# A change to a kernel

A Trainium2 kernel in raw Bass. Each change is traced through the code before it is run; then its result is given, and at the end why.

## The inputs

From the reference program:

~~~python
D_MODEL = 1024
BATCH = 1
SEQ = 1024
DEPTH = 2
GRID_W = 64
Q_BLOCK = 128
HEAD_DIM = 64
EPS = 1e-6
ROPE_THETA = 10000.0
A_HEADS = 8
A_KV_HEADS = 2
A_GROUPS = A_HEADS // A_KV_HEADS
A_Q = A_HEADS * HEAD_DIM
A_KV = A_KV_HEADS * HEAD_DIM
A_OUT = A_Q
B_HEADS = 8
B_NOPE = 64
B_ROPE = 32
B_V = 64
B_Q_LORA = 256
B_KV_LORA = 128
B_OUT = B_HEADS * B_V
C_HEADS = 16
C_KV_HEADS = 4
C_GROUPS = C_HEADS // C_KV_HEADS
C_Q = C_HEADS * HEAD_DIM
C_KV = C_KV_HEADS * HEAD_DIM
WINDOW = 128
EVEN_IN = A_Q + 2 * A_KV + A_OUT + B_Q_LORA + B_KV_LORA + B_ROPE + B_OUT
EVEN_MIX = A_OUT + B_OUT
ODD_IN = C_Q + 2 * C_KV + C_Q
ODD_MIX = C_Q
N_EVEN = (DEPTH + 1) // 2
N_ODD = DEPTH // 2
DEPTH_2 = 1
CHUNK = 64
D_MIX = D_MODEL
D_LRU = D_MIX // 2
LRU_BLOCKS = 8
LRU_BLOCK = D_LRU // LRU_BLOCKS
CONV_WIDTH = 4
LRU_C = 8.0
GLA_HEADS = 4
GLA_DV = (D_MIX - D_LRU) // GLA_HEADS
GLA_DK = GLA_DV // 2
GLA_K = GLA_HEADS * GLA_DK
GLA_V = GLA_HEADS * GLA_DV
GATE_RANK = 16
GATE_TAU = 16.0
def setup_inputs(seed=0):
    out = dict(first_inputs(seed))
    for name, value in second_inputs(seed + 1).items():
        if name != "x":
            out[name + "_2"] = value
    return out
def setup_inputs(seed=0):
    import zlib
    import numpy as np
    out = dict(_drawn_inputs(seed))
    spreads = {}
    factors = {'norm_w': 8.0,
     'a_q_norm': 8.0,
     'a_k_norm': 8.0,
     'b_q_lora_norm': 8.0,
     'b_kv_lora_norm': 8.0,
     'c_sink': 8.0,
     'norm1_2': 2.899,
     'lru_ba_2': 36.326,
     'lru_bi_2': 32.542,
     'gla_b_alpha_2': 8.0,
     'gla_norm_2': 6.818,
     'norm2_2': 4.29,
     'final_norm_2': 7.767,
     'conv_b_2': 3.217}
    for name, (base, spread) in spreads.items():
        noise = np.random.default_rng([zlib.crc32(name.encode()), seed]).standard_normal(out[name].shape)
        drawn = base * np.exp(spread * noise) if base else spread * noise
        out[name] = __import__('jax').numpy.asarray(drawn.astype(out[name].dtype))
    for name, factor in factors.items():
        out[name] = (out[name] * factor).astype(out[name].dtype)
    return out
~~~

## The kernel

This version passes the check below. Parts that the changes do not touch are left out, as marked.

~~~python
from contextlib import ExitStack
import numpy as np
import concourse.bass as bass
from concourse import mybir
F32 = mybir.dt.float32
F32R = mybir.dt.float32r
ALU = mybir.AluOpType
ACT = mybir.ActivationFunctionType
AX_X = mybir.AxisListType.X
P = 128
SEQ = 1024
DM = 1024
# ... lines 13 to 15 left out
HD = 64
# ... lines 17 to 55 left out
    at = angles(tok, B_ROPE)
# ... lines 57 to 65 left out
    at, where = 0, {}
# ... lines 67 to 70 left out
class Signal:
    def __init__(self, sem, known):
        self.sem, self.known, self.n, self.values = sem, known, 0, {}
    def up(self, *key, by=1):
        self.n += by
        self.values[key] = self.n
        return self.sem, by
    def landed(self, *key):
        return self.up(*key, by=16)
    def at(self, *key):
        return self.sem, (1 if self.known is None else self.known[key])
    def all_so_far(self):
        return self.sem, self.n
    def steps(self, *names):
        return [Step(self, name) for name in names]
# ... lines 86 to 88 left out
    def up(self, *key):
        return self.chain.up(self.name, *key)
    def at(self, *key):
        return self.chain.at(self.name, *key)
def rows(i, n=P):
    return slice(i * n, (i + 1) * n)
def halves(h):
    return slice(h * HALF, (h + 1) * HALF)
def build(nc, d, where, known):
# ... lines 98 to 100 left out
    def signal(name):
        signals[name] = Signal(ctx.enter_context(nc.semaphore(name)), known[name] if known else None)
        return signals[name]
    BASE = 16512
    def place(name, kb, shape, dt=F32):
        return nc.alloc_sbuf_tensor_at(name, shape, dt, offset=BASE + int(kb * 1024))
# ... lines 107 to 109 left out
    ps = ctx.enter_context(nc.psum_tensor("ps", [P, 8, HALF], F32))
# ... lines 111 to 134 left out
    MIX = place("MIX", 79.5, [P, DT, SEQ])
# ... lines 136 to 162 left out
    w_high, w_low, w_used = signal("w_high"), signal("w_low"), signal("w_used")
# ... lines 164 to 172 left out
    def act_high(t):
# ... lines 174 to 178 left out
        if user >= 0:
            act.wait_ge(*w_used.at(user))
        act.activation(high[:, :, :], raw[:, :, :], ACT.Copy).then_inc(*w_high.up(t))
# ... lines 182 to 185 left out
    def pe_feature(t, k, high, low):
# ... lines 187 to 196 left out
        if k == w.kt - 1:
            last.then_inc(*w_used.up(t))
# ... lines 199 to 214 left out
    def act_evict(t, dst, func=ACT.Copy, scale=1.0):
        act.wait_ge(*w_used.at(t))
        act.activation(dst, pair(2 * (t % 2), slice(0, tiles[t].m)), func, scale=scale).then_inc(*ev_act.up(t))
    even_in, odd_in, second_in = d["even_w_in"][0], d["odd_w_in"][0], d["w_in_2"][0]
    EVEN_LAT = [tile(cols(even_in, E_CQ + i * P)) for i in range(3)]
    EVEN_V = tile(cols(even_in, E_V))
    EVEN_KR = tile(cols(even_in, E_KR, B_ROPE), m=B_ROPE)
    QK_ORDER = (4, 0, 1, 2, 3)
    EVEN_QK = [tile(cols(even_in, E_Q + i * P)) for i in QK_ORDER]
    EVEN_GATES = [tile(cols(even_in, c0 + i * P)) for i in range(4) for c0 in (E_GA, E_GB)]
    EVEN_PROJ = EVEN_LAT + [EVEN_V, EVEN_KR] + EVEN_QK + EVEN_GATES
# ... lines 226 to 299 left out
    def dve_spread(n, rc, at=FIRST, spot=None):
# ... lines 301 to 305 left out
    def pe_spread(n, at=FIRST, spot=None, bank=6):
# ... lines 307 to 334 left out
    def act_split_mix(n, mix):
        for f in range(DT):
            act.activation(HH[:, f, :], mix(f), ACT.Copy).then_inc(*m_high.up(n, f))
    def dve_split_mix(n, mix):
        for f in range(DT):
            dve.wait_ge(*m_high.at(n, f))
            dve.tensor_tensor(HL[:, f, :], mix(f), HH[:, f, :].bitcast(F32), ALU.subtract).then_inc(*m_low.up(n, f))
    def dve_last_residual(t, gate=None, at=FIRST):
        f = DT - 1
        dve.wait_ge(*w_used.at(t))
# ... lines 345 to 347 left out
    def dve_residual(t, f, gate=None, at=FIRST):
        dve.wait_ge(*w_used.at(t))
# ... lines 350 to 473 left out
    def act_start():
# ... lines 475 to 483 left out
        for f in range(DT):
            act.wait_ge(*x_turned.at(f))
            act.activation(X[:, f, :], pair(2 * (f % 2)), ACT.Copy).then_inc(*x_copied.up(f))
# ... lines 487 to 545 left out
    def act_modulate():
        act.wait_ge(*mod_made.at(0, "gain"))
        for f in range(DT):
# ... lines 549 to 557 left out
            act.activation(HH[:, f, :], T1[:, f % 2, :], ACT.Copy).then_inc(*n_high.up(0, f))
# ... lines 559 to 571 left out
    rope_mm, rope_turned = signal("rope_pe").steps("mm", "turned")
    rope_copied, rope_sr = signal("rope_act").steps("copied", "sr")
    rope_ms, rope_rc, rope_spread, rope_parts, rope_added, rope_done = signal("rope_dve").steps(
        "ms", "rc", "spread", "parts", "added", "done")
    va_turned, va_copied, krs_high, krs_low = signal("va_turned"), signal("va_copied"), signal("krs_high"), signal("krs_low")
    lat_summed, lat_turned = signal("lat_pe").steps("summed", "turned")
    lat_copied, lat_sr, lat_high = signal("lat_act").steps("copied", "sr", "high")
    lat_ms, lat_rc, lat_spread, lat_scaled, lat_low = signal("lat_dve").steps("ms", "rc", "spread", "scaled", "low")
# ... lines 580 to 584 left out
    def sp_even_proj():
        sp_weights(EVEN_PROJ[0])
        sp_weights(EVEN_PROJ[1])
        sp_weights(EVEN_PROJ[2])
        sp.wait_ge(*x_copied.at(DT - 1))
        sp.dma_start(d["spill"], X[:, :, :]).then_inc(*x_spilled.landed(0))
        for j, t in enumerate(EVEN_PROJ):
            if 0 < j < len(EVEN_PROJ) - 2:
# ... lines 593 to 601 left out
            for n in MOD_ROWS.get(j, ()):
                sp_mod_rows(n)
    def act_rope_copy(t, r, gain, rows_=slice(0, P), square=True, G=None):
        g = (G if G is not None else RG0)[rows_, (r + 1) % 2, :]
        act.wait_ge(*w_used.at(t))
        if not square:
            act.activation(g, pair(2 * (t % 2), rows_), ACT.Copy, scale=gain).then_inc(*ev_act.up(t))
            return
        act.activation(g, pair(2 * (t % 2), rows_), ACT.Copy, scale=gain).then_inc(*rope_copied.up(r))
# ... lines 611 to 658 left out
    def pe_even_proj():
# ... lines 660 to 671 left out
        pe_two_tiles(EVEN_PROJ[0], EVEN_PROJ[1], HH, HL, lambda k: n_low.at(0, k))
        for j, t in enumerate(EVEN_PROJ):
# ... lines 674 to 697 left out
    def act_latent(c):
        t = EVEN_LAT[c]
        act.wait_ge(*w_used.at(t))
        act.activation(LAT[:, c, :], pair(2 * (t % 2)), ACT.Copy).then_inc(*lat_copied.up(c))
# ... lines 702 to 706 left out
    def act_latent_highs():
        for j, hi in enumerate((CQH[:, 0, :], CQH[:, 1, :], CKH[:, 0, :])):
            act.wait_ge(*lat_scaled.at(j))
            act.activation(hi, LAT[:, j, :], ACT.Copy).then_inc(*lat_high.up(j))
    def act_even_proj():
        act_two_tiles(EVEN_PROJ[0])
        act_modulate()
        act.wait_ge(*qk_gains.at())
        for j, t in enumerate(EVEN_PROJ):
            if j == 0:
                act_high(t + 2)
            elif 1 < j < len(EVEN_PROJ) - 1:
# ... lines 719 to 725 left out
            elif j == 12:
                act.activation(KRS[0:32, :], KRR[0:32, :], ACT.Copy).then_inc(*krs_high.up(0))
                act.activation(KRS[32:64, :], KRR[0:32, :], ACT.Copy).then_inc(*krs_high.up(1))
            elif j == 16:
                act_a_key(1)
            elif j == 17:
                act.wait_ge(*mk_summed.at(3))
                act_a_key(0)
                act_query(A, 0, 0)
                act_query(A, 0, 1)
            if j < 3:
                if j == 0:
                    act.wait_ge(*x_spilled.at(0))
                act_latent(j)
            elif j == 3:
                act_evict(t, VFA[:, :])
            elif j == 4:
                act_rope_copy(t, KR, 1.0, slice(0, B_ROPE), square=False)
            elif j < 10:
                r = j - 5
                if r:
                    act.wait_ge(*rope_added.at(r - 2))
                act_rope_copy(t, r, QKG[:, QK_ORDER[r]:QK_ORDER[r] + 1])
            else:
                i = j - 10
                act.wait_ge(*(rope_added.at(3) if i < 2 else rope_done.at(4)))
                act_evict(t, MIX[:, i // 2 + 4 * (i % 2), :], ACT.Silu)
    def pool_even_proj():
        for t in EVEN_PROJ:
            pool_low(t)
    def dve_latent_sums():
        dve.wait_ge(*lat_summed.at(1))
        dve.tensor_copy(S1[:, :], ps[:, 5, 0:TT]).then_inc(*lat_ms.up("second"))
        dve.wait_ge(*lat_ms.at("second"))
        dve.tensor_tensor(S1[:, :], ps[:, 4, 0:TT], S1[:, :], ALU.add).then_inc(*lat_ms.up("both"))
        dve.wait_ge(*lat_ms.at("both"))
        dve.tensor_scalar(SML[:, 0, 0, :], S1[:, :], 1.0 / B_QL, EPS, ALU.mult, ALU.add).then_inc(*lat_ms.up(0))
        dve.wait_ge(*lat_summed.at(2))
        dve.tensor_scalar(SML[:, 1, 0, :], ps[:, 6, 0:TT], 1.0 / B_KVL, EPS, ALU.mult, ALU.add).then_inc(*lat_ms.up(1))
        for n in range(2):
            dve.wait_ge(*lat_sr.at(n))
            dve.reciprocal(SML[:, n, 2, :], SML[:, n, 1, :]).then_inc(*lat_rc.up(n))
            dve.wait_ge(*lat_rc.at(n))
            dve.tensor_copy(WDL[:, n, :].rearrange("p (t n) -> p t n", t=TT),
                            SML[:, n, 2, :].unsqueeze(2).to_broadcast([P, TT, P])).then_inc(*lat_spread.up(n))
    def dve_latents():
        for j, (hi, lo, gain) in enumerate(((CQH[:, 0, :], CQL[:, 0, :], col["q_lora"][:, 0:1]),
                                            (CQH[:, 1, :], CQL[:, 1, :], col["q_lora"][:, 1:2]),
                                            (CKH[:, 0, :], CKL[:, 0, :], col["kv_lora"][:, 0:1]))):
            dve.wait_ge(*lat_turned.at(j // 2))
            dve.wait_ge(*lat_copied.at(j))
            dve.scalar_tensor_tensor(LAT[:, j, :], LAT[:, j, :], gain, pair(4 + 2 * (j // 2)), ALU.mult,
                                     ALU.mult).then_inc(*lat_scaled.up(j))
        for j, (hi, lo) in enumerate(((CQH[:, 0, :], CQL[:, 0, :]), (CQH[:, 1, :], CQL[:, 1, :]), (CKH[:, 0, :], CKL[:, 0, :]))):
            dve.wait_ge(*lat_high.at(j))
            dve.tensor_tensor(lo, LAT[:, j, :], hi.bitcast(F32), ALU.subtract).then_inc(*lat_low.up(j))
    def dve_even_proj():
        dve_modulate()
        dve.tensor_scalar(QKG[:, 0:4], col["a_q_norm"].to_broadcast([P, 4]), HD ** -0.5, None, ALU.mult)
        dve.tensor_copy(QKG[:, 4:5], col["a_k_norm"]).then_inc(*qk_gains.up())
        dve_latent_sums()
        dve_latents()
        dve.wait_ge(*rope_mm.at(KR))
        dve_rope_add(KR, KRR[0:B_ROPE, :], COSB, SINB, slice(0, B_ROPE))
        dve.wait_ge(*va_turned.at())
        dve.tensor_copy(VA[:, :, :].rearrange("p t n -> p (t n)"), pair(4)).then_inc(*va_copied.up())
        for j in range(6, len(EVEN_PROJ)):
            r = j - 7
            if 1 <= r < 6:
                dve_rope_scale(r - 1)
            if 0 <= r < 5:
                dve.wait_ge(*rope_mm.at(r))
                dve_rope_norm(r)
                dve.wait_ge(*rope_added.at(r - 1))
                dve_rope_add(r, QKA[:, QK_ORDER[r], :], COSA, SINA)
            if j == 13:
                for i in range(2):
                    dve.wait_ge(*krs_high.at(i))
                    dve.tensor_tensor(KRS[64 + 32 * i:96 + 32 * i, :], KRR[0:32, :], KRS[0:32, :].bitcast(F32),
                                      ALU.subtract).then_inc(*krs_low.up(i))
            for n in MOD_ROWS.get(j, ()):
                if n and n % DT == 0:
                    dve_mod_part(n // DT - 1)
                dve_mod_rows(n)
        dve_mod_part(3)
        dve_a_key(1)
        dve_a_key(0)
        for piece in range(2):
# ... lines 814 to 826 stand in the diff
    def pool_in_turn():
        pool.wait_ge(*pool_made.all_so_far())
    N = A_HEADS * TT
    def two(name, first, second, shape):
        return [place(f"{name}{i}", kb, shape, F32R) for i, kb in enumerate((first, second))]
    class Dense:
        pass
    A = Dense()
    A.QD1, A.QD2 = two("A_QD1", 3, 192, [P, SEQ]), two("A_QD2", 7, 196, [P, SEQ])
    A.VS = two("A_VS", 75, 200, [P, TT, P])
    A.KS = two("A_KS", 11, 31, [P, SEQ])
    A.OT, A.O2 = place("A_OT", 188, [P, 2, 2 * P]), place("A_O2", 190, [P, 2, 2 * P])
# ... lines 839 to 845 stand in the diff
    A.passes = lambda h: ((A.QD1[h % 2], A.KS[h // 4]), (A.QD2[h % 2], A.KS[h // 4]))
    A.v_of = lambda h: h // 4
    A.v_first = lambda h: h % 4 == 0
    A.values = lambda h: VA[:, :, rows(h // 4, HD)]
    B = Dense()
    QN, KN, QR = place("QN", 143.5, [P, 4, SEQ]), place("KN", 159.5, [P, 4, SEQ]), place("QR", 175.5, [P, 2, SEQ])
    VB = place("VB", 47, [P, TT, B_HEADS * HD])
    B.QD1, B.QD2 = two("B_QD1", 3, 15, [P, SEQ]), two("B_QD2", 7, 19, [P, SEQ])
    B.VS = two("B_VS", 35, 39, [P, TT, P])
    B.KS, B.QRS = two("B_KS", 11, 23, [P, SEQ]), two("B_QRS", 31, 27, [P, SEQ])
    B.OT, B.O2 = place("B_OT", 43, [P, 2, 2 * P]), place("B_O2", 45, [P, 2, 2 * P])
# ... lines 857 to 863 stand in the diff
    B.passes = lambda h: ((B.QD1[h % 2], B.KS[h % 2]), (B.QD2[h % 2], B.KS[h % 2]), (B.QRS[h % 2], KRS))
    B.v_of = lambda h: h % 2
    B.v_first = lambda h: True
    B.values = lambda h: VB[:, :, rows(h, HD)]
    def rope_parts_of(h):
        a = 32 * (h % 4)
        return a, (a + 64) % P, (a + 32) % P, (a + 96) % P
# ... lines 871 to 889 stand in the diff
            eng.wait_ge(*k_high.at(g, h))
            eng.tensor_tensor(D.KS[h % 2][HD - base:2 * HD - base, :], KN[base:base + HD, h // 2, :],
                              D.KS[h % 2][base:base + HD, :].bitcast(F32), ALU.subtract).then_inc(*k_low.up(g, h))
        else:
            src, parts = QR[rows(h % 4, 32), h // 4, :], rope_parts_of(h)
            at = parts[piece - 1]
            eng.wait_ge(*r_high.at(g, h, 1))
            eng.tensor_tensor(D.QRS[h % 2][at:at + 32, :], src, D.QRS[h % 2][parts[0]:parts[0] + 32, :].bitcast(F32),
                              ALU.subtract).then_inc(*r_low.up(g, h, piece - 3))
    def pool_values(D, h):
        g, v = D.tag, D.VS[D.v_of(h)]
        if g == "B" and h >= 2:
            pool.wait_ge(*pv_done.at(g, 4 * (h - 2) + 3))
        if h:
            pool_in_turn()
        pool.tensor_copy(v[:, :, 0:HD], D.values(h)).then_inc(*v_high.up(g, h))
        pool.wait_ge(*v_high.at(g, h))
        pool.tensor_tensor(v[:, :, HD:P], D.values(h), v[:, :, 0:HD].bitcast(F32), ALU.subtract).then_inc(*v_low.up(g, h))
    def pe_dense(D):
        g = D.tag
        for s in range(N + 4):
            if s < N:
                h, q, b = s // 8, s % 8, 2 * (s % 2)
                if q == 0:
                    q_low, k_low, r_low = lows(h)
                    pe.wait_ge(*q_low.at(g, h, 1))
                    if g == "B":
                        pe.wait_ge(*k_low.at(g, h))
                        pe.wait_ge(*r_low.at(g, h, 1))
                if s >= 2:
                    pe.wait_ge(*e_done.at(g, s - 2))
                passes = D.passes(h)
                for n, (qs, ks) in enumerate(passes):
                    for j in range(2):
                        last = pe.matmul(ps[:, b + j, :], qs[:, rows(q)], ks[:, halves(j)], start=(n == 0),
                                         stop=(n == len(passes) - 1))
                last.then_inc(*s_done.up(g, s))
            if 2 <= s < N + 2:
                p = s - 2
                pe.wait_ge(*e_done.at(g, p))
                for j in range(2):
                    if p >= 1:
                        pe.wait_ge(*l_out.at(g, p - 1, j))
                    for k in range(4):
                        last = pe.transpose(ps[:, 4 + j, rows(k)], D.PR[:, p % 3, rows(4 * j + k)], IDENT[:, :])
                    last.then_inc(*t_done.up(g, p, j))
            if s >= 4:
                p = s - 3 - s % 2
                pg, h = p // 2, p // 8
                if s % 2 == 0:
                    pe.wait_ge(*l_out.at(g, p, 1))
                    if p % 8 == 1 and D.v_first(h):
                        pe.wait_ge(*v_low.at(g, h))
                    if pg >= 2:
                        pe.wait_ge(*o2_done.at(g, pg - 2))
                for k in range(4 * (s % 2), 4 * (s % 2) + 4):
                    for n, pt in enumerate((D.PTH, D.PTL)):
                        last = pe.matmul(ps[:, 6 + pg % 2, 0:2 * P], D.VS[D.v_of(h)][:, k, :], pt[pg % 2][:, k, :],
                                         start=(k == 0 and n == 0), stop=(k == TT - 1 and n == 1))
                if s % 2 == 1:
                    pe.wait_ge(*ri_wide.at(g, pg))
                    for k in range(2):
                        last = pe.transpose(ps[0:HD, 6 + pg % 2, rows(2 + k)], D.RID[:, k, :], IDENT[:, :])
                    last.then_inc(*pv_done.up(g, pg))
    def dve_dense(D):
        g = D.tag
        for s in range(N + 6):
            if s < N:
                dve.wait_ge(*s_done.at(g, s))
                dve.tensor_reduce(NM[:, s % 4:s % 4 + 1], pair(2 * (s % 2)), AX_X, ALU.max, negate=True).then_inc(
                    *m_done.up(g, s))
            if 2 <= s < N + 2:
                p = s - 2
                if p >= 4 and p % 2 == 0:
                    dve.wait_ge(*pv_done.at(g, p // 2 - 2))
                for j in range(2):
                    dve.wait_ge(*h_out.at(g, p, j))
                    at = (slice(0, P), slice(4 * j, 4 * j + 4), rows(p % 2))
                    dve.tensor_tensor(D.PTL[p // 2 % 2][at], ps[:, 4 + j, :].rearrange("p (k n) -> p k n", k=4),
                                      D.PTH[p // 2 % 2][at].bitcast(F32), ALU.subtract).then_inc(*l_out.up(g, p, j))
            if 3 <= s < N + 2 and s % 2 == 1:
                pg = (s - 3) // 2
                c = slice(2 * (pg % 2), 2 * (pg % 2) + 2)
                dve.wait_ge(*e_done.at(g, 2 * pg + 1))
                if pg >= 2:
                    dve.wait_ge(*ri_wide.at(g, pg - 2))
                dve.reciprocal(RI[:, c], RS[:, c]).then_inc(*ri_done.up(g, pg))
            if s >= 7 and s % 2 == 1:
# ... lines 978 to 986 stand in the diff
                dve.tensor_tensor(D.O2[o, pg % 2, :], ps[0:HD, 6 + pg % 2, 0:2 * P], D.OT[o, pg % 2, :],
                                  ALU.add).then_inc(*o2_done.up(g, pg))
    def act_dense(D, beside=None):
        g = D.tag
        for s in range(N + 6):
            c = slice(s % 4, s % 4 + 1)
            if 2 <= s < N + 2:
                p = s - 2
                if p >= 4 and p % 2 == 0:
                    act.wait_ge(*pv_done.at(g, p // 2 - 2))
                for j in range(2):
                    act.wait_ge(*t_done.at(g, p, j))
                    act.activation(D.PTH[p // 2 % 2][:, 4 * j:4 * j + 4, rows(p % 2)],
                                   ps[:, 4 + j, :].rearrange("p (k n) -> p k n", k=4), ACT.Copy).then_inc(*h_out.up(g, p, j))
            if s < N:
                act.wait_ge(*m_done.at(g, s))
                if s >= 3:
                    act.wait_ge(*t_done.at(g, s - 3, 1))
                act.activation(D.PR[:, s % 3, :], pair(2 * (s % 2)), ACT.Exp, bias=NM[:, c],
                               accum_out=RS[:, c]).then_inc(*e_done.up(g, s))
# ... lines 1007 to 1020 stand in the diff
    def pool_dense(D, beside=None):
        g = D.tag
        pool_values(D, 0)
        for s in range(N + 6):
            if 3 <= s < N + 2 and s % 2 == 1:
                pg = (s - 3) // 2
                pool.wait_ge(*ri_done.at(g, pg))
                if pg:
                    pool.wait_ge(*pv_done.at(g, pg - 1))
                pool_in_turn()
                pool.tensor_copy(D.RID[:, :, :], RI[:, 2 * (pg % 2):2 * (pg % 2) + 2].unsqueeze(2).to_broadcast(
                    [P, 2, HD])).then_inc(*ri_wide.up(g, pg))
            if s >= 7 and s % 2 == 1:
                pg = (s - 6) // 2
# ... lines 1035 to 1051 stand in the diff
    UV, UVH, UVL = (place("UV", 204, [P, B_HEADS * HD]), place("UVH", 44.5, [P, B_HEADS * HD], F32R),
                    place("UVL", 204, [P, B_HEADS * HD], F32R))
    uv_in, uv_high, uv_low, vb_done, vb_copied = (signal("uv_in"), signal("uv_high"), signal("uv_low"), signal("vb_done"),
                                                  signal("vb_copied"))
    def act_a_key(g):
        act.wait_ge(*rope_done.at(0))
        if g:
            act.wait_ge(*krs_low.at(1))
        act.activation(A.KS[g][rows(g, HD), :], QKA[rows(g, HD), 4, :], ACT.Copy).then_inc(*k_high.up("A", g))
    def dve_a_key(g):
        dve.wait_ge(*k_high.at("A", g))
        dve.tensor_tensor(A.KS[g][rows(1 - g, HD), :], QKA[rows(g, HD), 4, :], A.KS[g][rows(g, HD), :].bitcast(F32),
                          ALU.subtract).then_inc(*first_lows[1].up("A", g))
    def act_attention_a():
        def beside(s):
            if s in (16, 18):
                act_high(B_PROJ[(s - 16) // 2])
            elif s == 20:
                act.wait_ge(*uv_in.at())
                act.activation(UVH[:, :], UV[:, :], ACT.Copy).then_inc(*uv_high.up())
        act_dense(A, beside)
    def dve_attention_a():
        dve_dense(A)
    def pe_attention_a():
        pe.wait_ge(*first_lows[1].at("A", 0))
        pe.wait_ge(*ev_act.at(EVEN_PROJ[-1]))
        pe_dense(A)
    def pool_attention_a():
        pool.wait_ge(*va_copied.at())
        def beside(s):
            if s in (18, 20):
                t = B_PROJ[(s - 18) // 2]
                pool_in_turn()
                pool_low(t)
                pool.wait_ge(*w_low.at(t))
            elif s == 22:
                pool.wait_ge(*uv_high.at())
                pool_in_turn()
                pool.tensor_tensor(UVL[:, :], UV[:, :], UVH[:, :].bitcast(F32), ALU.subtract).then_inc(*uv_low.up())
                pool.wait_ge(*uv_low.at())
        pool_dense(A, beside)
    BG, BT2 = place("BG", 63, [P, 2, SEQ]), place("BT2", 196, [P, SEQ])
    B_SCALE = (B_NOPE + B_ROPE) ** -0.5
    VB_AFTER = 4
    def sp_b_proj():
        for t in B_PROJ[:2]:
            sp_weights(t)
        sp.wait_ge(*w_used.at(EVEN_PROJ[-1]))
        sp.dma_start(UV[:, :], d["b_w_uv"][0].rearrange("c h e -> c (h e)")).then_inc(*uv_in.landed())
        for t in B_PROJ[2:]:
            sp_weights(t)
    def pe_b_values(t):
        if t >= 2:
            pe.wait_ge(*vb_copied.at(t - 2))
        else:
            pe.wait_ge(*l_out.at("A", N - 1, t))
        for n, (c, w) in enumerate(((CKH, UVH), (CKL, UVH), (CKH, UVL))):
            last = pe.matmul(ps[:, 4 + t % 2, :], c[:, 0, rows(t)], w[:, :], start=(n == 0), stop=(n == 2))
        last.then_inc(*vb_done.up(t))
    def pe_b_proj():
        pe.wait_ge(*e_done.at("A", N - 1))
        pe.wait_ge(*uv_low.at())
        for i, t in enumerate(B_PROJ):
            high, low = (CKH, CKL) if B_PARTS[i][0] == "k" else (CQH, CQL)
            pe_tile(t, high, low)
            if 3 <= i < 5:
                r = i - 3
                if r == 0:
                    pe.wait_ge(*o2_done.at("A", N // 2 - 1))
                else:
                    pe.wait_ge(*rope_parts.at("B0", 0))
                pe_rope_swap(B_PROJ[2 + r], r, SWAPB, G=BG).then_inc(*rope_mm.up(f"B{r}"))
            if VB_AFTER <= i < VB_AFTER + 4:
                pe_b_values(2 * (i - VB_AFTER))
                pe_b_values(2 * (i - VB_AFTER) + 1)
    def act_b_proj():
        for i, t in enumerate(B_PROJ):
            part, n = B_PARTS[i]
            if 1 <= i < len(B_PROJ) - 1:
                act_high(t + 1)
            if part == "n":
                act_evict(t, QN[:, n, :], scale=B_SCALE)
            elif part == "r":
                act_rope_copy(t, n, B_SCALE, square=False, G=BG)
            else:
                act_evict(t, KN[:, n, :])
            if i == 2:
                act_query(B, 0, 0)
                act_query(B, 0, 1)
            elif i == 3:
                act_query(B, 0, 2)
            if VB_AFTER <= i < VB_AFTER + 4:
                for v in range(2 * (i - VB_AFTER), 2 * (i - VB_AFTER) + 2):
                    act.wait_ge(*vb_done.at(v))
                    act.activation(VB[:, v, :], ps[:, 4 + v % 2, :], ACT.Copy).then_inc(*vb_copied.up(v))
            if i == 7:
                act.wait_ge(*rope_added.at("B0"))
                act.wait_ge(*mixed.at("A", N // 2 - 1))
                act_query(B, 0, 3)
                act_query(B, 0, 4)
    def pool_b_proj():
        pool_in_turn()
        for t in B_PROJ[2:]:
            pool_low(t)
    def dve_b_proj():
        for piece in range(3):
            rest_query(dve, B, 0, piece)
        for r in range(2):
            g, dst = BG[:, (r + 1) % 2, :], QR[:, r, :]
            dve.wait_ge(*rope_mm.at(f"B{r}"))
            if r:
                dve.wait_ge(*rope_added.at("B0"))
# ... lines 1164 to 1167 left out
        for piece in (3, 4):
            rest_query(dve, B, 0, piece)
# ... lines 1170 to 1180 left out
    def pool_attention_b():
        pool.wait_ge(*vb_copied.at(TT - 1))
        pool.wait_ge(*w_used.at(B_PROJ[-1]))
        def beside(s):
            if s == 18:
                pool_in_turn()
# ... lines 1187 to 1189 left out
    def sp_even_out():
        sp.wait_ge(*rope_added.at("B1"))
        sp_weights(EVEN_OUT[0])
        sp.wait_ge(*mixed.at("B", N // 2 - 1))
# ... lines 1194 to 1207 left out
    def act_even_out():
        act.wait_ge(*mixed.at("B", N // 2 - 1))
        act_split_mix(0, lambda f: MIX[:, f, :])
        act_out_tiles(EVEN_OUT, 1)
        act_root(1)
    def pool_even_out():
        pool_in_turn()
        for t in EVEN_OUT[1:]:
            pool_low(t)
    def dve_even_out():
        dve.wait_ge(*mixed.at("B", N // 2 - 1))
        dve_split_mix(0, lambda f: MIX[:, f, :])
# ... lines 1220 to 1236 left out
    def mix_of(f):
        return GATE67[:, 25 * (f - 6), :] if f >= 6 else MIX[:, f, :]
    def mix_pair(i, n):
        return GATE67[:, 0:26:25, rows(n)] if i == C_KV - 1 else MIX[:, 2 * i:2 * i + 2, rows(n)]
# ... lines 1241 to 1262 left out
    def act_odd_proj():
# ... lines 1264 to 1268 left out
        def evict(i, t):
# ... lines 1270 to 1275 left out
            else:
# ... lines 1277 to 1280 left out
                if i == 19:
                    act.wait_ge(*w_used.at(t))
# ... lines 1283 to 1354 left out
    c_biased, c_low, c_inverse, c_gated, c_added, c_key_low0, c_query_low0, c_sinks = signal("c_dve").steps(
        "biased", "low", "inverse", "gated", "added", "key_low0", "query_low0", "sinks")
    c_raised, c_high, c_moved, c_key_high, c_query_high, c_sink = signal("c_act").steps(
        "raised", "high", "moved", "key_high", "query_high", "sink")
    c_pool = signal("c_pool")
    c_mixed, c_wide, c_bias, c_v_high, c_values, c_key_low, c_query_low = c_pool.steps(
        "mixed", "wide", "bias", "v_high", "values", "key_low", "query_low")
# ... lines 1362 to 1492 left out
    def act_c_keys(i):
        base = (i % 2) * HD
        for r in range(2):
            act.activation(C_KH[rows(r, HD), i, :], KC[base:base + HD, i // 2, :], ACT.Copy).then_inc(*c_key_high.up(i, r))
    def act_c_query(t):
# ... lines 1498 to 1501 left out
        act.activation(C_QH[t % 4][:, :], QC[:, t, :], ACT.Copy).then_inc(*c_query_high.up(t))
    def act_c_sinks(i):
# ... lines 1504 to 1506 left out
        act.activation(C_SB[:, :, WIN:WIN + 1], NSINK[:, 4 * i:4 * i + 4].unsqueeze(2), ACT.Copy).then_inc(*c_sink.up(i))
# ... lines 1508 to 1516 left out
    def act_c_high(u):
# ... lines 1518 to 1521 left out
        act.activation(high, turned, ACT.Copy).then_inc(*c_high.up(u))
    def act_c_move(g):
        act.wait_ge(*c_summed.at(g))
        act.activation(C_OT[0:HD, :], ps[HD:P, 6, :], ACT.Copy).then_inc(*c_moved.up(g))
    def act_attention_c():
        act.wait_ge(*w_used.at(ODD_PROJ[-1]))
# ... lines 1528 to 1580 left out
    def pool_c_mix(g):
        i, n = g // TT, g % TT
        mix = mix_pair(i, n)
        pool.wait_ge(*c_added.at(g))
        c_pool_in_turn()
        pool.tensor_tensor(mix, C_O2[g % 2][:, :].rearrange("p (t n) -> p t n", t=2),
                           C_G[:, g % 2, :].rearrange("p (t n) -> p t n", t=2), ALU.mult).then_inc(*c_mixed.up(g))
    def pool_attention_c():
        pool.wait_ge(*w_used.at(ODD_PROJ[-1]))
# ... lines 1590 to 1694 left out
    lru_r, lru_i, lru_e, lru_th, lru_rt = signal("lru_act").steps("r", "i", "e", "th", "rt")
    lru_conv, lru_ix, lru_sq, lru_x, lru_h = signal("lru_dve").steps("conv", "ix", "sq", "x", "h")
    gla_mm, kd_turned, v_turned, state_mm = signal("gla_pe").steps("mm", "kd_turned", "v_turned", "state_mm")
    gla_z, gla_abs, gla_exp, gla_ln, gla_dec, gla_decay, v_copied = signal("gla_act").steps(
        "z", "abs", "exp", "ln", "dec", "decay", "v_copied")
    gla_lg, gla_bc, gla_left, gla_kd, kd_copied, state = signal("gla_dve").steps(
        "lg", "bc", "left", "kd", "kd_copied", "state")
    o_mm, o_sums, o_turned = signal("o_pe").steps("mm", "sums", "turned")
    o_sq, o_sr = signal("o_act").steps("sq", "sr")
    o_moved, o_ms, o_rc, o_spread, o_done, gate_mixed = signal("o_dve").steps("moved", "ms", "rc", "spread", "done", "mixed")
# ... lines 1705 to 1848 left out
    def act_values(f):
        act.wait_ge(*v_turned.at(f))
        act.activation(VT[:, :, rows(f)], pair(4 + 2 * (f % 2)).rearrange("p (t n) -> p t n", t=TT),
                       ACT.Copy).then_inc(*v_copied.up(f))
# ... lines 1853 to 1860 left out
    def act_mix_high(f):
        act.wait_ge(*gate_mixed.at(f))
        act.activation(HM[:, f, :], MIX[:, f, :], ACT.Copy).then_inc(*m_high.up(2, f))
    def act_scale():
        act.wait_ge(*spread_turned.at(2))
        act.activation(SCALE, pair(4), ACT.Copy).then_inc(*scale_copied.up())
# ... lines 1867 to 1944 left out
    def dve_scan(t):
# ... lines 1946 to 1948 left out
        dve.tensor_tensor_scan(MIX[:, t, :], AG[:, :], IG[:, :], 0.0, ALU.mult, ALU.add).then_inc(*lru_h.up(t))
# ... lines 1950 to 1978 left out
    def dve_output_move(hd):
        dve.wait_ge(*o_sq.at(hd))
        dve.tensor_scalar(MIX[:, 4 + hd, :], pair(4 + 2 * (hd % 2)), col["gla_norm"], None, ALU.mult).then_inc(*o_moved.up(hd))
# ... lines 1982 to 1990 left out
    def dve_output_scale(hd):
        dve.wait_ge(*o_turned.at(hd))
        dve.tensor_tensor(MIX[:, 4 + hd, :], MIX[:, 4 + hd, :], pair(4 + 2 * (hd % 2)), ALU.mult).then_inc(*o_done.up(hd))
    def dve_mix(f):
# ... lines 1995 to 1999 left out
        dve.tensor_tensor(MIX[:, f, :], MIX[:, f, :], GATE[:, (f + 13) % 2, :], ALU.mult).then_inc(*gate_mixed.up(f))
        dve.wait_ge(*m_high.at(2, f))
        dve.tensor_tensor(LM[:, f, :], MIX[:, f, :], HM[:, f, :].bitcast(F32), ALU.subtract).then_inc(*m_low.up(2, f))
# ... lines 2003 to 2046 left out
    def sp_second_out():
        sp_weights(S_OUT[0])
        sp_weights(S_OUT[1])
        sp.wait_ge(*w_used.at(S_PROJ[-1]))
# ... lines 2051 to 2067 left out
        act_out_tiles(S_OUT, 3, more, at=LAST)
# ... lines 2069 to 2084 left out
        dve_last_residual(t, at=LAST)
# ... lines 2086 to 2142 left out
    def sp_ffn():
        sp_pair(0)
        for j in range(NPAIR):
# ... lines 2146 to 2148 left out
            else:
                sp.wait_ge(*w_used.at(S_OUT[-1]))
# ... lines 2151 to 2158 left out
    def act_weight_high(j, o):
# ... lines 2160 to 2168 left out
        act.activation(WSH[:, q % RING, :, :], src, ACT.Copy).then_inc(*ws_high.up(q))
# ... lines 2170 to 2178 left out
    def act_block_high(f):
        c, i = divmod(f, HK)
        act.wait_ge(*b_raw.at(f))
        act.activation(HC[c][:, :, 0, i, :], RAW[c][:, :, i, :], ACT.Copy).then_inc(*b_high.up("block", f))
# ... lines 2183 to 2197 left out
    def act_operand_high(o):
        if o in (M4, M1):
            act.wait_ge(*ws_used.at(at_use(NPLAIN - 1, 3)))
        for i, c in enumerate(CHUNKS):
            act.wait_ge(*b_sum.at(o, i))
            act.activation(OPERAND[o][:, 0, c, :], BR[o][:, c, :], ACT.Copy).then_inc(*b_high.up(o, i))
# ... lines 2204 to 2300 left out
    def act_a_high(j, h):
# ... lines 2302 to 2304 left out
        act.activation(buffers(j)[0][:, halves(h)], CU[:, halves(h)], ACT.Copy).then_inc(*a_high.up(j, h))
    def act_copy_products(j, o):
        act.wait_ge(*ws_used.at(at_use(j, o)))
        for i, dst in enumerate({M3: (CG[:, N2], CU[:, N2]), M5: (CG[:, N1],), M2: (CU[:, N1],)}[o]):
            act.wait_ge(*(product_made if o == M5 or i == 0 and o == M3 else a_low).at(j - 1, last_half(j - 1)))
            act.activation(dst, ps[:, BANK[o], :], ACT.Copy).then_inc(*m_copied.up(j, o, i))
    def act_out_high(j):
# ... lines 2312 to 2316 left out
        act.activation(buffers(j)[2][:, :], OW[:, :], ACT.Copy).then_inc(*ow_high.up(j))
# ... lines 2318 to 2401 left out
    def dve_add(j, name, after, dst, a, b, op=ALU.add, copied=None, waits=()):
# ... lines 2403 to 2490 left out
    x_gained, out_act = signal("end_act").steps("gained", "out")
# ... lines 2492 to 2520 left out
    def act_end():
        for f in range(DT):
            act.wait_ge(*y_added.at(LAST_Y, f))
            act_square(4, f, at=LAST)
            act.activation(XG[:, f, :], LAST.x[:, f, :], ACT.Copy, scale=col["final2"][:, f:f + 1]).then_inc(*x_gained.up(f))
        act_root(4)
        act.wait_ge(*rc_made.at(4))
        for t in range(1, TT, 2):
            act.wait_ge(*out_turned.at(t))
            act.activation(OUT[:, t, :], pair(PAIRS[t % 4]), ACT.Copy, scale=RC[:, t:t + 1]).then_inc(*out_act.up(t))
# ... lines 2531 to 2631 left out
~~~

## The check

Each version is built for the chip and then run in the instruction-level simulator with its race detector on. The run must end, and the outputs must be finite and agree with the reference within bounds. A version can fail by a data race, a semaphore race, a deadlock, NaN or inf, wrong values, a read of memory that it has not written, or a refusal by the build. The simulator fills memory that was never written with NaN and refuses most reads of bytes that still belong to an earlier tile.

## Change 1, to the kernel above

~~~diff
--- before.py
+++ after.py
@@ -814,13 +814,13 @@
             rest_query(dve, A, 0, piece)
     s_done, m_done, e_done, ri_done, p_scaled = (signal("s_done"), signal("m_done"), signal("e_done"), signal("ri_done"),
                                                  signal("p_scaled"))
-    gated = signal("gated")
+    ri_moved = signal("ri_moved")
     t_done, h_out, l_out, pv_done, ot_done, o2_done = (signal("t_done"), signal("h_out"), signal("l_out"),
                                                        signal("pv_done"), signal("ot_done"), signal("o2_done"))
     q_high, k_high, r_high = signal("q_high"), signal("k_high"), signal("r_high")
     pool_made = signal("pool_made")
-    mixed, ri_wide, v_high, v_low, bias_low, *pool_lows = pool_made.steps("mixed", "ri_wide", "v_high", "v_low", "bias_low",
-                                                                          "q_low", "k_low", "r_low")
+    mixed, ri_wide, v_high, v_low, pool_gated, pool_q_high, *pool_lows = pool_made.steps(
+        "mixed", "ri_wide", "v_high", "v_low", "gated", "q_high", "q_low", "k_low", "r_low")
     first_lows = signal("first_low").steps("q_low", "k_low", "r_low")
     def lows(h):
         return pool_lows if h else first_lows
@@ -839,7 +839,7 @@
     A.PR = place("A_PR", 143.5, [P, 3, SEQ])
     A.PTH = [place("A_PTH0", 155.5, [P, TT, 2 * P], F32R), place("A_PTH1", 163.5, [P, TT, 2 * P], F32R)]
     A.PTL = [place("A_PTL0", 171.5, [P, TT, 2 * P], F32R), place("A_PTL1", 179.5, [P, TT, 2 * P], F32R)]
-    A.RID = place("A_RID", 187.5, [P, 2, HD])
+    A.RID, A.RIS = place("A_RID", 187.5, [P, 2, HD]), place("A_RIS", 43, [P, 2 * P])
     A.tag = "A"
     A.q = lambda h: QKA[rows(h % 2, HD), h // 2, :]
     A.mix = lambda h: h // 2
@@ -857,7 +857,7 @@
     B.PR = place("B_PR", 183.5, [P, 3, SEQ])
     B.PTH = [place("B_PTH0", 119.5, [P, TT, 2 * P], F32R), place("B_PTH1", 127.5, [P, TT, 2 * P], F32R)]
     B.PTL = [place("B_PTL0", 135.5, [P, TT, 2 * P], F32R), place("B_PTL1", 195.5, [P, TT, 2 * P], F32R)]
-    B.RID = place("B_RID", 203.5, [P, 2, HD])
+    B.RID, B.RIS = place("B_RID", 203.5, [P, 2, HD]), place("B_RIS", 67, [P, 2 * P])
     B.tag = "B"
     B.q = lambda h: QN[rows(h % 2, HD), h // 2, :]
     B.mix = lambda h: 4 + h // 2
@@ -871,19 +871,22 @@
     def act_query(D, h, piece):
         g, base = D.tag, (h % 2) * HD
         if piece < 2:
-            if h >= 2 and piece == 0:
-                act.wait_ge(*s_done.at(g, 8 * (h - 2) + 7))
             act.activation(D.QD1[h % 2][rows(piece, HD), :], D.q(h), ACT.Copy).then_inc(*q_high.up(g, h, piece))
         elif piece == 2:
             act.activation(D.KS[h % 2][base:base + HD, :], KN[base:base + HD, h // 2, :], ACT.Copy).then_inc(*k_high.up(g, h))
         else:
             src, at = QR[rows(h % 4, 32), h // 4, :], rope_parts_of(h)[piece - 3]
             act.activation(D.QRS[h % 2][at:at + 32, :], src, ACT.Copy).then_inc(*r_high.up(g, h, piece - 3))
+    def pool_query(D, h, piece):
+        g = D.tag
+        if h >= 2 and piece == 0:
+            pool.wait_ge(*s_done.at(g, 8 * (h - 2) + 7))
+        pool.tensor_copy(D.QD1[h % 2][rows(piece, HD), :], D.q(h)).then_inc(*pool_q_high.up(g, h, piece))
     def rest_query(eng, D, h, piece):
         g, base = D.tag, (h % 2) * HD
         q_low, k_low, r_low = lows(h)
         if piece < 2:
-            eng.wait_ge(*q_high.at(g, h, 1))
+            eng.wait_ge(*(pool_q_high if h else q_high).at(g, h, 1))
             eng.tensor_tensor(D.QD2[h % 2][rows(piece, HD), :], D.q(h), D.QD1[h % 2][base:base + HD, :].bitcast(F32),
                               ALU.subtract).then_inc(*q_low.up(g, h, piece))
         elif piece == 2:
@@ -978,9 +981,6 @@
                 pg = (s - 6) // 2
                 h = pg // 4
                 o = rows(h % 2, HD)
-                mix = MIX[o, D.mix(h), rows(pg % 4, 2 * P)]
-                dve.wait_ge(*pv_done.at(g, pg))
-                dve.tensor_tensor(mix, ps[0:HD, 6 + pg % 2, 2 * P:4 * P], mix, ALU.mult).then_inc(*gated.up(g, pg))
                 dve.wait_ge(*ot_done.at(g, pg))
                 if pg >= 2:
                     dve.wait_ge(*mixed.at(g, pg - 2))
@@ -1007,14 +1007,18 @@
             if s >= 6 and s % 2 == 0:
                 pg = (s - 5) // 2
                 act.wait_ge(*pv_done.at(g, pg))
+                if pg:
+                    act.wait_ge(*pool_gated.at(g, pg - 1))
+                act.activation(D.RIS[rows(pg // 4 % 2, HD), :], ps[0:HD, 6 + pg % 2, 2 * P:4 * P],
+                               ACT.Copy).then_inc(*ri_moved.up(g, pg))
                 if pg >= 2:
                     act.wait_ge(*o2_done.at(g, pg - 2))
                 act.activation(D.OT[rows(pg // 4 % 2, HD), pg % 2, :], ps[HD:P, 6 + pg % 2, 0:2 * P],
                                ACT.Copy).then_inc(*ot_done.up(g, pg))
             h = s // 8 + 1
             if h < 8:
-                for piece in {1: (0, 1), 3: (2,), 4: (3, 4)}.get(s % 8, ()):
-                    if piece < 2 or g == "B":
+                for piece in {3: (2,), 4: (3,), 5: (4,)}.get(s % 8, ()):
+                    if g == "B":
                         act_query(D, h, piece)
             if beside:
                 beside(s)
@@ -1035,17 +1039,23 @@
                 h = pg // 4
                 o = rows(h % 2, HD)
                 mix = MIX[o, D.mix(h), rows(pg % 4, 2 * P)]
-                pool.wait_ge(*gated.at(g, pg))
+                pool.wait_ge(*ri_moved.at(g, pg))
+                pool_in_turn()
+                pool.tensor_tensor(mix, D.RIS[o, :], mix, ALU.mult).then_inc(*pool_gated.up(g, pg))
                 pool.wait_ge(*o2_done.at(g, pg))
                 pool_in_turn()
                 pool.tensor_tensor(mix, D.O2[o, pg % 2, :], mix, ALU.mult).then_inc(*mixed.up(g, pg))
             h = s // 8 + 1
             if h < 8:
-                for piece in {1: (0,), 2: (1,), 3: (2,), 4: (3,), 5: (4,)}.get(s % 8, ()):
+                if s % 8 == 1:
+                    for piece in range(2):
+                        pool_in_turn()
+                        pool_query(D, h, piece)
+                for piece in {2: (0,), 3: (1,), 4: (2,), 5: (3,), 6: (4,)}.get(s % 8, ()):
                     if piece < 2 or g == "B":
                         pool_in_turn()
                         rest_query(pool, D, h, piece)
-                if s % 8 == 5 and D.v_first(h):
+                if s % 8 == 7 and D.v_first(h):
                     pool_values(D, h)
             if beside:
                 beside(s)
~~~

### Trace

**Step 1. The hunks in order.**
- Signals: `gated` goes and `ri_moved` comes. The `pool_made` chain loses `bias_low` and gains `pool_gated` and `pool_q_high`.
- `A.RIS`: 1 KiB at 43. `B.RIS`: 1 KiB at 67.
- `act_query` loses its wait on `s_done` for h >= 2. New `pool_query` writes `QD1[h % 2]`. `rest_query` waits on `pool_q_high` when h > 0.
- `dve_dense` loses the wait on `pv_done(pg)` and the multiply from PSUM into `mix`.
- `act_dense` copies `ps[0:HD, 6 + pg % 2, 2P:4P]` to `RIS`. Its query pieces become {3: 2, 4: 3, 5: 4}, for B only.
- `pool_dense` multiplies `mix` by `RIS`. It runs `pool_query` at s % 8 == 1 and the low pieces at 2 to 6, and it calls `pool_values` at 7.

**Step 2. The chain of names.** Nine names unpack as mixed, ri_wide, v_high, v_low, gated, q_high, and three into `pool_lows`. `lows(h)` still unpacks three. Any use of `bias_low` in left-out lines cannot be seen; the printed C part has its own `c_bias`.

**Step 3. Increments on `pool_made`.** Could two be pending at once? `pool_in_turn()` waits for `all_so_far` before the gated multiply, before the mixed multiply, before each `pool_query`, and before each `rest_query`. In `pool_values`, `v_low` follows a wait on `v_high`. The mixed multiply reads the `mix` that the gated multiply wrote, and the in-turn wait between them covers that. No pair is left loose.

**Step 4. PSUM banks 6 and 7.** For pg=0, PE ends at s=5 with `pv_done(0)`. ACT at s=6 waits for it, reads partitions 0-63 into `RIS`, then partitions 64-127 into `OT` and raises `ot_done(0)`. DVE at s=7 waits on `ot_done(0)` and only then reads the bank, so the removed `pv_done` wait is implied. PE returns to bank 6 for pg=2 after `o2_done(0)`, which follows `ot_done(0)`. The Trainium skill, in its PSUM page, calls the ScalarE queue strict FIFO, so the earlier `RIS` copy precedes the `OT` copy. All three engines take turns. GpSimd reads only SBUF here (`RIS`, `mix`), so its operands are legal.

**Step 5. `RIS` reuse and space.** ACT waits on `pool_gated(pg-1)` before writing again: s=8 waits on pool's s=7. `A_RIS` covers 43-44; `B_VS1` ends at 43 and `UVH` starts at 44.5. `B_RIS` covers 67-68, inside `BG` index 1 (67-71), which is the r=0 buffer. ACT waited on `rope_added("B0")` at i == 7, so those reads are over. Whether weight buffers of `EVEN_OUT` reach 67 is in left-out lines.

**Step 6. The wait removed from ACT.** Pieces 2 to 4 for B overwrite `KS[h % 2]` and `QRS[h % 2]`. For h=2, piece 2 runs at s=11, after ACT waited on `m_done(11)`. DVE raised that after `s_done(11)`, later than the needed `s_done(7)`. For h=7, s=51 and the need is `s_done(47)`. Ordered in both cases.

**Step 7. Cycles.** Pool at s=5 waits for `r_high(h,1)` from ACT s=5; ACT s=5 needs only `m_done(5)` and `t_done`. Pool s=7 needs `ri_moved(0)` (ACT s=6), `pv_done(1)` (PE s=7) and `o2_done(0)` (DVE s=7). PE s=8 needs pool's lows from s=3, or s=6 for B. ACT s=8 needs pool s=7. Middle trip: pool s=13 needs `ri_moved(3)` from ACT s=12, which needs `pool_gated(2)` from pool s=11. Values at s=7 serve PE s=12; for A, h=4, s=31 serves s=36. Tail: pool s=N+5=69 takes pg=31, and ACT gave `ri_moved(31)` at s=68. No cycle appears.

**Step 8. Where `mix` comes from.** The gates are evicted by ACT before it enters attention, so `ri_moved` on the same FIFO queue covers Pool's first read.

**Step 9. `pool_query` for A, h=1.** What orders Pool at s=1? Its code is `if h >= 2 and piece == 0: pool.wait_ge(*s_done...)`, so with h=1 there is no wait beyond `pool_in_turn()`. Pool's history is `pool_low` for all of `EVEN_PROJ`, then `pool.wait_ge(*va_copied.at())`, then `pool_values(A, 0)`, which waits only on its own copy. Trip s=0 does nothing, because `3 <= s` fails, s % 8 is 0 and `beside` starts at 18.

Source first: `A.q(1)` is `QKA[64:128, 0, :]`, written by DVE's rope. ACT waits on `rope_done.at(4)` from j=12 on. If Pool's last `pool_low` waits on the last tile's `w_high`, raised around j=16, the rope is finished. That wait is in left-out lines, but it is plausible.

**Step 10. The destination of that write.** `A.QD1[1]` is at 192-196, and `A.QD2[1]` at 196-200 follows at s=2. Who used those bytes before? PE reads `HH` and `HL` up to the last tile of `EVEN_PROJ`, each [P, 8, 1024] at 32 KiB. Their placement is not printed. The layout points to it: `MIX` ends at 111.5, the dense A buffers of the high region start at 143.5, and 143.5 to 207.5 is exactly 64 KiB.

`sp_b_proj` places `sp.wait_ge(*w_used.at(EVEN_PROJ[-1]))` right before the DMA into `UV` at 204, which treats the high region as read until the last projection tile. Buffers that can be written before the projection is over, such as `A_QD1[0]` at 3, `A_QD2[0]` at 7, `A_KS` at 11 and 31, and `A_VS[0]` at 75, stay outside it.

**Step 11. Did Pool ever learn of `w_used(EVEN_PROJ[-1])`?** In the old code Pool's first touch of 196 was `rest_query`, after `q_high("A",1,1)`. ACT raised that at s=1, following `act_evict` of the last tile and `m_done(1)`, so the whole projection was finished. Now `rest_query` waits on `pool_q_high`, Pool's own signal, and the link to ACT is gone. `va_copied` belongs to the middle of the projection. A `w_high` of the last tile is raised before PE multiplies that tile. The waits of `pe_attention_a` bind PE alone.

Pool therefore may write `A_QD1[1]` and `A_QD2[1]` while PE still reads the normalized input's low part for the last gate tiles. Nothing orders the two. On a real schedule Pool is also early, since it needs none of PE's last matmuls. B is different: `pool_attention_b` waits on `w_used.at(B_PROJ[-1])`.

**Step 12. Weighing.** The rest of the change holds: the bank turns, the `RIS` reuse, the implied waits on ACT and the absence of a cycle. The fault is Pool's unguarded write at 192 on the first trips of attention A, against PE's projection reads, which come before any other questionable access. It depends on the unprinted placement of `HL`, strongly indicated by the `UV` wait. Corrupted gates could give wrong values too, but the race detector should report first. The forecast is a data race.

Verdict before the run: it fails with a data race (chance of passing: 9 in 100).

### Result

The version failed with a data race.

~~~text
RaceCondition: Single-core race (core 0)
WRITE(A_QD11_131) without proper synchronization with prior op READ(HL_84) which is PE instruction #1087, but this WRITE is only synchronized with PE instructions through #1052.
Prior Instruction I-1916 :  PE Matmult out=[dt.float32@ps_set:[[4096, 128], [1, 512]]] in=[dt.float32r@HL_84_set+4096:[[8192, 128], [1, 512]], dt.float32r@WH_81_set+512:[[2048, 128], [1, 128]]] start_tensor_calc=False stop_tensor_calc=False tile_size=(128, 128) tile_position=(0, 0) 
Current Instruction I-22445 :  PL TensorCopy wait:S[pool_made]>=2 out=[dt.float32r@A_QD11_131_set:[[1024, 64], [1, 1024]]] in=[dt.float32@QKA_107_set+327680:[[5120, 64], [1, 1024]]]  update:S[pool_made]++1
~~~

## Trying a fix

Step 11 found it: Pool's write of `A_QD1[1]` (I-22445, `A_QD11_131`) races PE's read of `HL_84` (I-1916, PE #1087), because Pool is synchronized with PE only through #1052. Pool needs its own wait on `w_used.at(EVEN_PROJ[-1])`, as `pool_attention_b` has for `B_PROJ`.

~~~diff
--- before.py
+++ after.py
@@ -1089,4 +1089,5 @@
     def pool_attention_a():
         pool.wait_ge(*va_copied.at())
+        pool.wait_ge(*w_used.at(EVEN_PROJ[-1]))
         def beside(s):
             if s in (18, 20):
~~~

The last projection tile raises `w_used` on its final matmul, so every earlier PE read of `HL` precedes Pool's writes at 192 and 196. Pool's lows for `EVEN_PROJ` are already issued, so no cycle appears, and the wait adds no increment. The risk left is a second hidden fault: the bytes of `A_RIS` at 43 and `B_RIS` at 67 may likely meet weight buffers placed in left-out lines. Chance of passing: 84 in 100.

The patched version passed the check.

The run confirms the cure in the simulator; the patched version was not run on a chip. The wait adds slightly more order than the fault needs: it also holds back `pool_values(A, 0)`, whose `A_VS0` at 75 lies outside the raced bytes. Placing it before `pool_query` for h=1 would leave that copy free of it, untested. The clash feared at 43 and 67, a guess at left-out lines, did not show.

## Why change 1 failed

A wait on an engine's own signal carries no order from another engine. Before the change ACT wrote `A_QD1[1]` itself, after its wait on `w_used` of the last tile in `act_evict`, and Pool's `rest_query` took that order from ACT through `q_high`. The Trainium skill's TensorE page says matmuls complete in program order, so the last tile's count covers every earlier read.

A chip would be exposed too. The Trainium skill's architecture page says the engines run in parallel and synchronize only through semaphores, so an early Pool write could change the operand of a gate matmul.

The trace in hindsight. Steps 9 to 11 decided it: no wait for h=1, the bytes at 192, and the lost link through `q_high`. The result settles the placement of `HL`, which is left out and which step 10 inferred from the layout; it lies under `A_QD1[1]`.

The sum in step 10 is right: `A_PR` starts at 143.5, and 143.5 to 207.5 is 64 KiB. It does not prove where `HH` and `HL` lie. The printed read of `HL`, 4096 elements (16 KiB) in, would fall at 191.5 to 193.5 if `HL` started at 175.5, which fits the reported overlap.

Step 9 rested on an unseen wait in `pool_low`, and step 5 left the `EVEN_OUT` buffers open; the pass of the patched version reports no fault at either.

To carry over. When a write moves to another engine, list the waits the old engine had already passed, and check that the new engine is ordered, by its own waits or through other engines, after the last read and write of whatever previously held those bytes, and after the writes of what it reads.
